# A change to a kernel

A Trainium2 kernel in raw Bass. Each change is traced through the code before it is run; then its result is given, and at the end why.

## The inputs

From the reference program:

~~~python
D_MODEL = 1024
BATCH = 1
SEQ = 512
DEPTH = 1
CTX_LEN = 256
GRID_W = 64
N_MOD = 6
POOL_WINDOWS = (2, 4, 8, 16)
N_POOL_GROUPS = len(POOL_WINDOWS)
POOL_GROUP_DIM = D_MODEL // 8
D_POOL = N_POOL_GROUPS * POOL_GROUP_DIM
HEAD_DIM = 64
N_HEADS = D_MODEL // HEAD_DIM
D_RWKV = N_HEADS * HEAD_DIM
N_DIR = 2
LORA_W = 64
LORA_A = 64
LORA_G = 128
SHORT_CONV = 3
D_CONV = 3 * D_RWKV + N_DIR * LORA_W + N_DIR * LORA_A + LORA_G
N_BRANCHES = 2
D_IN = D_POOL + D_CONV + N_BRANCHES * D_MODEL
GN_EPS = 64e-5
RMS_EPS = 1e-6
DECAY_OFFSET = 0.5
N_GROUPS = 4
EXPERTS_PER_GROUP = 8
N_EXPERTS = N_GROUPS * EXPERTS_PER_GROUP
TOP_K = 2
D_EXPERT = D_MODEL // 4
kernel_name = 'hybrid_pool_rwkv7_hmoe_dit'
_drawn_inputs = setup_inputs
def setup_inputs(seed: int = 0) -> dict:
    key = jax.random.key(seed)
    ks = iter(jax.random.split(key, 40))
    L = DEPTH
    def nrm(shape, scale):
        return jax.random.normal(next(ks), shape, jnp.float32) * scale
    conv_base = jnp.array([0.25, 0.5, 0.25], jnp.float32)[None, :, None]
    return {
        'x': nrm((BATCH, SEQ, D_MODEL), 1.0),
        'c': nrm((BATCH, D_MODEL), 1.0),
        'ctx': nrm((BATCH, CTX_LEN, D_MODEL), 1.0),
        'c_ctx': nrm((D_MODEL,), 1.0),
        'ada_w': nrm((L, D_MODEL, N_MOD * D_MODEL), 0.5 * D_MODEL ** -0.5),
        'ada_b': nrm((L, N_MOD * D_MODEL), 0.02),
        'norm_gains': 1.0 + nrm((L, 4, D_MODEL), 0.05),
        'w_in': nrm((L, D_MODEL, D_IN), D_MODEL ** -0.5),
        'conv_w': conv_base + nrm((L, SHORT_CONV, D_CONV), 0.05),
        'pool_w': nrm((L, N_POOL_GROUPS, POOL_GROUP_DIM, POOL_GROUP_DIM), POOL_GROUP_DIM ** -0.5),
        'pool_scale': 1.0 + nrm((L, D_POOL), 0.05),
        'pool_proj': nrm((L, D_POOL, D_MODEL), D_POOL ** -0.5),
        'w0': jax.random.uniform(next(ks), (L, N_DIR, D_RWKV), jnp.float32, -6.0, 0.0),
        'w2': nrm((L, N_DIR, LORA_W, D_RWKV), 0.1),
        'a0': nrm((L, N_DIR, D_RWKV), 0.5),
        'a2': nrm((L, N_DIR, LORA_A, D_RWKV), 0.1),
        'g2': nrm((L, LORA_G, D_RWKV), LORA_G ** -0.5),
        'k_k': 0.85 + nrm((L, D_RWKV), 0.05),
        'k_a': 1.0 + nrm((L, D_RWKV), 0.05),
        'r_k': nrm((L, N_HEADS, HEAD_DIM), 0.1),
        'lnx_w': 1.0 + nrm((L, D_RWKV), 0.05),
        'lnx_b': nrm((L, D_RWKV), 0.02),
        'rwkv_proj': nrm((L, D_RWKV, D_MODEL), D_RWKV ** -0.5),
        'w_out': nrm((L, D_MODEL, D_MODEL), D_MODEL ** -0.5),
        'router_group_w': nrm((L, D_MODEL, N_GROUPS), D_MODEL ** -0.5),
        'router_group_b': nrm((L, N_GROUPS), 0.01),
        'router_expert_w': nrm((L, D_MODEL, N_EXPERTS), D_MODEL ** -0.5),
        'router_expert_b': nrm((L, N_EXPERTS), 0.01),
        'expert_w_gate': nrm((L, N_EXPERTS, D_MODEL, D_EXPERT), D_MODEL ** -0.5),
        'expert_w_up': nrm((L, N_EXPERTS, D_MODEL, D_EXPERT), D_MODEL ** -0.5),
        'expert_w_down': nrm((L, N_EXPERTS, D_EXPERT, D_MODEL), D_EXPERT ** -0.5),
    }
def setup_inputs(seed=0):
    import zlib
    import numpy as np
    out = dict(_drawn_inputs(seed))
    spreads = {}
    factors = {'lnx_b': 3.52}
    for name, (base, spread) in spreads.items():
        noise = np.random.default_rng([zlib.crc32(name.encode()), seed]).standard_normal(out[name].shape)
        drawn = base * np.exp(spread * noise) if base else spread * noise
        out[name] = __import__('jax').numpy.asarray(drawn.astype(out[name].dtype))
    for name, factor in factors.items():
        out[name] = (out[name] * factor).astype(out[name].dtype)
    return out
~~~

## The kernel

This version passes the check below. Parts that the changes do not touch are left out, as marked.

~~~python
from contextlib import ExitStack
import concourse.bass as bass
import numpy as np
from concourse import mybir
F32 = mybir.dt.float32
U32 = mybir.dt.uint32
I32 = mybir.dt.int32
ALU = mybir.AluOpType
ACT = mybir.ActivationFunctionType
AX = mybir.AxisListType
ds = bass.ds
P = 128
D = 1024
KT = D // P
SEQ, CTX = 512, 256
# ... lines 16 to 20 left out
GRID_W = 64
WINDOWS = (2, 4, 8, 16)
NG, EPG, NE = 4, 8, 32
# ... lines 24 to 46 left out
def pool_table():
    rows = SEQ // GRID_W
# ... lines 49 to 58 left out
def flat(ap, at, n):
    names = "abcdefg"[:len(ap.shape)]
    return ap.rearrange(f"{' '.join(names)} -> ({' '.join(names)})")[ds(at, n)]
class Order:
    def __init__(self, sem, names):
        self.sem, self.names = sem, names
        self.at = {n: k + 1 + len(names) for k, n in enumerate(names)}
# ... lines 66 to 72 left out
    def value(self, name, i=0, back=0):
        return i * len(self.names) + (self.at[name] - back * len(self.names))
def begin(nc, g, I, lr_w, lr_loaded):
    NT, NF, H = TOK // P, 2 * D // 512, 32
    with ExitStack() as ctx:
        sb = lambda n, s, d=F32: ctx.enter_context(nc.sbuf_tensor(n, s, d))
        sem = lambda n: ctx.enter_context(nc.semaphore(n))
        xs, st = g["space"].rearrange("p (t n) -> p t n", n=D), sb("x_stat", [P, 4, NT])
        spare = g["bonus"][:, :, :].rearrange("p k t -> p (k t)")
        xn, sq = spare[:, 0:2 * D].rearrange("p (u n) -> p u n", u=2), spare[:, 2 * D:3 * D]
        rows = spare[:, 3 * D:4 * D].rearrange("p (q n) -> p q n", q=NF // 2)
# ... lines 84 to 88 left out
        pt = ctx.enter_context(nc.psum_tensor("mod_pt", [P, 2, 4, P], F32))
        x_loaded, w_loaded = [sem(f"x_loaded{t}") for t in range(NT)], [sem(f"ada_first{n}") for n in range(NF)]
        c_loaded, small = sem("c_loaded"), sem("small")
        sig_s, lhs_s, summed, meaned, root_s, normed, turned, raw_s = (sem(f"bg_{n}") for n in ("sig", "lhs", "summed", "meaned", "root", "normed", "turned", "raw"))
        mod_s, rows_s, cols_s, ready = sem("bg_mod"), sem("bg_rows"), sem("bg_cols"), sem("bg_ready")
        hT, mod = g["hT"], g["mod"]
        with nc.Block() as block:
            @block.sync
            def _(sp):
                sp.dma_start(cvec[:, :, :], I["cvecs"]).then_inc(c_loaded, 16)
                for t in range(NT):
                    src = I["ctx"][t * P:t * P + P, :] if t < CTX // P else I["x"][(t - 2) * P:(t - 1) * P, :]
                    sp.dma_start(xs[:, t, :], src).then_inc(x_loaded[t], 16)
                sp.dma_start(g["masks"][:, :, :], I["masks"]).then_inc(small, 16)
                sp.dma_start(g["chan"][:, :], I["chan"]).then_inc(small, 16)
                sp.dma_start(bias[:, :], I["ada_b"][:, 0:2 * D]).then_inc(small, 16)
                for n in range(NF):
                    sp.dma_start(w[:, n, :, :], I["ada_w"][n]).then_inc(w_loaded[n], 16)
                sp.dma_start(lr_w[:, :, :, :], I["w_lr"]).then_inc(lr_loaded, 16)
# ... lines 108 to 129 left out
            def _(dve):
# ... lines 131 to 147 left out
                for q in range(NF // 2):
                    dve.wait_ge(cols_s, q + 1)
                    for h in range(2):
                        for v in range(2):
                            at = 2 * H * h + H * v
# ... lines 153 to 187 left out
def low_rank_inputs(nc, g, I, w, wl, first_loads):
    with ExitStack() as ctx:
        sb = lambda n, s, d=F32: ctx.enter_context(nc.sbuf_tensor(n, s, d))
        sem = lambda n: ctx.enter_context(nc.semaphore(n))
# ... lines 192 to 197 left out
            def _(sp):
                first_loads(sp)
            @block.tensor
            def _(pe):
                pe.wait_ge(wl, 16)
                for j in range(3):
                    for part, (a, n) in enumerate(((CTX, SEQ), (0, CTX))):
                        if j == 2 and part == 1:
                            continue
                        for k in range(KT):
                            last = pe.matmul(ps[j][part][:, 0:n], w[:, j, k, :], hT[:, k, a:a + n], start=(k == 0), stop=(k == KT - 1))
                    last.then_inc(mm, 1)
            @block.vector
            def _(dve):
                for j in range(3):
                    dve.wait_ge(mm, j + 1)
                    tap = lambda q: chan[:, 16 + 3 * j + q:17 + 3 * j + q]
                    for part, (a, n) in enumerate(((CTX, SEQ), (0, CTX))):
                        if j == 2 and part == 1:
                            continue
                        s = ps[j][part]
                        dve.tensor_scalar(y[:, j, a:a + n], s[:, 0:n], tap(1), None, ALU.mult)
                        dve.drain()
                        dve.scalar_tensor_tensor(out=y[:, j, a + 1:a + n], in0=s[:, 0:n - 1], scalar=tap(0), in1=y[:, j, a + 1:a + n], op0=ALU.mult, op1=ALU.add)
                        dve.drain()
                        dve.scalar_tensor_tensor(out=y[:, j, a:a + n - 1], in0=s[:, 1:n], scalar=tap(2), in1=y[:, j, a:a + n - 1], op0=ALU.mult, op1=ALU.add)
                        dve.drain()
                    dve.drain().then_inc(cv, 1)
                dve.tensor_copy(xa[:, :], y[:, 1, :])
            @block.scalar
            def _(act):
                act.wait_ge(cv, 1)
                act.activation(xw[:, :], y[:, 0, :], ACT.Tanh)
                act.wait_ge(cv, 3)
                act.activation(xg[:, :], y[:, 2, CTX:TOK], ACT.Sigmoid)
def prepare_buffers(nc, ctx):
    sb = lambda n, s: ctx.enter_context(nc.sbuf_tensor(n, s, F32))
    return sb("pr_w", [P, 2, PREPW]), sb("pr_par", [P, 2, NPAR]), [ctx.enter_context(nc.semaphore(f"pr_wl{u}")) for u in range(2)]
def prepare(nc, g, I, w, par, wload):
    with ExitStack() as ctx:
        sb = lambda n, s, d=F32: ctx.enter_context(nc.sbuf_tensor(n, s, d))
        sem = lambda n: ctx.enter_context(nc.semaphore(n))
# ... lines 240 to 262 left out
        stored = [sem("pr_st0"), sem("pr_st1")]
# ... lines 264 to 273 left out
        def body(u):
            return w[:, u, :].rearrange("p (j n) -> p j n", n=P), lambda q: par[:, u, q:q + 1]
        with nc.Block() as block:
            @block.sync
            def _(sp):
# ... lines 279 to 281 left out
                def store(m, mt):
                    sp.wait_ge(dve_s, dve_o.value("conv_v", m))
                    sp.dma_start(g["v_dram"].rearrange("c p m t -> p c (m t)")[:, :, ds(mt, C)],
                                 v[:, :].rearrange("p (c t) -> p c t", t=C)).then_inc(vstored, 16)
# ... lines 286 to 411 left out
            def _(pool):
                pool_o.start(pool)
                with pool.Fori(0, KT // 2) as i:
                    for u in range(2):
                        m = i * 2 + u
                        rate = rates[:, u, :, :]
                        pool.wait_ge(dve_s, dve_o.value("kraw", m))
                        for d in range(2):
                            pool.wait_ge(act_s, act_o.value(f"sig_a{d}", m))
                            pool.tensor_tensor(kd[:, d, :], rate[:, d, :], k_ka[:, :], ALU.mult)
                            pool.drain()
                            pool_o.done(f"kd{d}", pool.tensor_tensor(kd[:, d, :], kd[:, d, :], k_rest[:, :], ALU.add))
# ... lines 424 to 512 left out
def recurrence(nc, g):
    Q = KT // 2
    OWN = (slice(0, HD), slice(HD, P))
# ... lines 516 to 540 left out
    with ExitStack() as ctx:
        sem = lambda nm: ctx.enter_context(nc.semaphore(nm))
        sb = lambda nm, s: ctx.enter_context(nc.sbuf_tensor(f"rc_{nm}", [P, 2] + s, F32))
# ... lines 544 to 560 left out
        def slot(stage, i, d):
            return bank[:, unit_at[(stage, i, d)] % 4, :, :]
        with nc.Block() as block:
            @block.sync
            def _(sp):
                NY = P * KT * C
# ... lines 567 to 573 left out
                def store(i):
                    sp.wait_ge(dve_s, dve_at[("Y", i, 0)])
                    at = (chunk_of(0, i) - CTX_CHUNKS) * NY
                    sp.dma_start(g["y_chunks"][0:1, at:at + NY].rearrange("a (p n) -> (a p) n", p=P),
                                 yc[i % 2][:, :, :, :].rearrange("p q s t -> p (q s t)")).then_inc(y_stored[i % 2], 16)
# ... lines 579 to 597 left out
            def _(pe):
# ... lines 599 to 611 left out
                def operands(i, part):
# ... lines 613 to 615 left out
                    for j in range(Q):
                        p = part % 2 * Q + j
                        for b in range(2):
                            at = OWN[b]
# ... lines 620 to 627 left out
                def state_products(i, d):
                    u, w = i % 2, 2 * C if i >= CTX_CHUNKS else C
                    out = begin("P", i, d)
                    to = lambda q, s, b: out[OWN[b], q // 2, (q % 2 * 2 + s) * P:(q % 2 * 2 + s) * P + w]
# ... lines 632 to 642 left out
                def across(stage, i, d, lhs, rhs, there):
                    out = begin(stage, i, d)
                    for q in range(Q):
                        for s in range(2):
                            for b in range(2):
                                at, to, k = (OWN[s], OWN[b], s) if there else (OWN[b], OWN[s], b)
# ... lines 649 to 754 left out
            def _(act):
                act.wait_ge(g["u_made"], SEQ // P)
                act.activation(g["u"][:, SEQ // P - 1, :], bank[:, 3, 0, :], ACT.Copy).then_inc(g["u_read"], 1)
                for s, i, d in UNITS:
# ... lines 759 to 763 left out
                    if s == "Z":
                        w, at = 2 * C if i >= CTX_CHUNKS else C, d % 2 * Q
# ... lines 766 to 813 left out
            def _(dve):
# ... lines 815 to 818 left out
                for s, i, d in by_dve:
# ... lines 820 to 824 left out
                    if s == "T1":
# ... lines 826 to 828 left out
                        for side in range(2):
                            at = OWN[side]
# ... lines 831 to 855 left out
def pool_buffers(nc, ctx):
    sb = lambda n, s: ctx.enter_context(nc.sbuf_tensor(n, s, F32))
    space = sb("pl_w_box", [P, KT * D])
    return {"space": space, "pw": sb("pl_pw", [P, 4, P]), "box": space[:, :].rearrange("p (j t n) -> p j t n", j=4, n=SEQ),
            "w_out": space[:, :].rearrange("p (k n) -> p k n", k=KT), "pw_loaded": ctx.enter_context(nc.semaphore("pl_pw_loaded")),
            "boxed": [ctx.enter_context(nc.semaphore(f"pl_box{j}")) for j in range(4)]}
def read_out(nc, g, I, ry, py, merged, pb, later, next_loads):
    with ExitStack() as ctx:
        sb = lambda n, s, d=F32: ctx.enter_context(nc.sbuf_tensor(n, s, d))
        sem = lambda n: ctx.enter_context(nc.semaphore(n))
        NT = SEQ // P
# ... lines 867 to 879 left out
        gate, gated = sem("ro_gates"), sem("ro_gated")
        chan = g["chan"]
        N = 2 * KT
        with nc.Block() as block:
            @block.sync
            def _(sp):
                box = lambda j: sp.dma_start(pb["box"][:, j, :, :], I["pool_box"][j]).then_inc(pb["boxed"][j], 16)
                box(0)
                sp.dma_start(y0[:, :, :, :].rearrange("p c k t -> p c (k t)"),
                             g["y_chunks"][0:1, :].rearrange("a (c p n) -> (a p) c n", c=LAT_CHUNKS, p=P)).then_inc(y_loaded, 16)
                sp.dma_start(pb["pw"][:, :, :], I["pool_w"]).then_inc(pb["pw_loaded"], 16)
                sp.dma_start(g2[:, :], I["g2"]).then_inc(loaded, 16)
                for j in range(1, 4):
                    box(j)
                next_loads(sp)
            @block.tensor
            def _(pe):
# ... lines 897 to 910 left out
                for j in range(N + 5):
# ... lines 912 to 925 left out
                    if j >= 6 and j % 2 == 0:
# ... lines 927 to 931 left out
                        pe.matmul(gates[:, :], g2[:, k * P:k * P + P], g["xg"][:, :], start=True, stop=True).then_inc(gate, 1)
            @block.scalar
            def _(act):
                def read_pool(n):
                    j = n // 2
                    act.wait_ge(pool_made, n + 1)
                    if n % 2 == 0:
                        act.activation(diff[:, j, :], pooled[:, :], ACT.Copy).then_inc(pool_read, 1)
                    else:
                        act.activation(py[:, j, :], pooled[:, :], ACT.Copy, scale=chan[:, 41 + j:42 + j]).then_inc(pool_read, 1)
                read_pool(0)
                for j in range(N + 2):
# ... lines 944 to 948 left out
                    if j >= 2:
                        t = j - 2
                        if t % 2 == 1:
# ... lines 952 to 958 left out
                            act.activation(two, two, ACT.Exp, scale=-0.5).then_inc(rs_s, 2)
# ... lines 960 to 962 left out
            def _(dve):
                dve.tensor_scalar(b2[:, :], chan[:, 33:41], 2.0, None, ALU.mult)
                for j in range(N + 5):
# ... lines 966 to 968 left out
                    if j >= 5:
# ... lines 970 to 973 left out
                        if t % 2 == 1:
# ... lines 975 to 983 left out
                            dve.wait_ge(gate, k + 1)
                            dve.tensor_tensor(out, out, gates[:, :], ALU.mult).then_inc(gated, 1)
MG = 2 * KT + 4 + KT
def merge_buffers(nc, ctx):
    return ctx.enter_context(nc.sbuf_tensor("mg_w", [P, 2, MG, P], F32)), [ctx.enter_context(nc.semaphore(f"mg_loaded{u}")) for u in range(2)]
def merge(nc, g, I, py, ry, merged, w, loaded, next_loads):
    NR, HK = 4 * D // 512, KT // 2
    with ExitStack() as ctx:
        sb = lambda n, s, d=F32: ctx.enter_context(nc.sbuf_tensor(n, s, d))
        sem = lambda n: ctx.enter_context(nc.semaphore(n))
        sig = sb("mg_sig", [P, 2, 2, SEQ])
        acc, brow = sb("mg_acc", [P, 2, 512]), sb("mg_brow", [1, 2, 512])
# ... lines 996 to 1002 left out
        with nc.Block() as block:
# ... lines 1004 to 1026 left out
            def _(pe):
                def rest(n, bank):
                    pe.wait_ge(half_read, 2 * n + 2)
                    pe.matmul(bank[0:32, :], g["mask"]("ones")[:, 0:32], acc[:, n % 2, :], start=True, stop=True).then_inc(row_s, 1)
                for m in range(KT):
# ... lines 1032 to 1037 left out
                    for j, (name, w0, n, src) in enumerate((("gp", 0, KT, None), ("gr", KT, KT, None), ("pp", 2 * KT, 4, py), ("rp", 2 * KT + 4, KT, ry))):
# ... lines 1039 to 1042 left out
                            rhs = hT[:, k, CTX:TOK] if src is None else src[:, k, :]
                            last = pe.matmul(ps[u][j][:, :], w[:, u, w0 + k, :], rhs, start=(k == 0), stop=(k == n - 1))
# ... lines 1045 to 1054 stand in the diff
                    u = m % 2
                    if m >= 2:
                        act.wait_ge(merged_s, m - 1)
                    for k, name in enumerate(("gp", "gr")):
                        act.wait_ge(made[name], m + 1)
                        act.activation(sig[:, u, k, :], ps[u][k][:, :], ACT.Sigmoid).then_inc(opened, 1)
# ... lines 1061 to 1090 left out
def project_out(nc, g, I, merged, x1, logits, w, w_loaded, ew, wl):
    NT = SEQ // P
    with ExitStack() as ctx:
        sb = lambda n, s, d=F32: ctx.enter_context(nc.sbuf_tensor(n, s, d))
        sem = lambda n: ctx.enter_context(nc.semaphore(n))
        spare = g["bonus"][:, :, :].rearrange("p k t -> p (k t)")
        rows, sq = spare[:, 0:3 * D].rearrange("p (a n) -> p a n", a=3), spare[:, 3 * D:4 * D]
# ... lines 1098 to 1103 left out
        pt = ctx.enter_context(nc.psum_tensor("po_pt", [P, KT, P], F32))
# ... lines 1105 to 1110 left out
        with nc.Block() as block:
            @block.sync
            def _(sp):
                sp.dma_start(rw[:, :, :], I["router_w"]).then_inc(loaded, 16)
                sp.dma_start(rb[:, :], I["router_b"]).then_inc(loaded, 16)
                sp.dma_start(rows[:, :, :].rearrange("p a n -> p (a n)"), g["mod_rows"][:, 0:3 * D].to_broadcast([P, 3 * D])).then_inc(loaded, 16)
                for j in range(2):
                    sp.dma_start(gains[:, j, :], I["gains"][j:j + 1, :].to_broadcast([P, D])).then_inc(loaded, 16)
                for t in range(NT):
                    sp.dma_start(x1[:, t, :], I["x"][t * P:t * P + P, :]).then_inc(xload, 16)
                for u in range(EARLY):
                    load_expert(sp, I, ew[u], wl[u], u * P * EXPERT_W)
                for t in range(NT):
                    sp.wait_ge(dve_x, t + 1)
                    sp.dma_start(g["x1_dram"][t * P:t * P + P, :], x1[:, t, :]).then_inc(x1st, 16)
                    sp.wait_ge(dve_f, t + 1)
                    sp.dma_start(g["f_dram"][t * P:t * P + P, :], f[:, t % 2, :]).then_inc(fst[t % 2], 16)
                for u in range(2):
                    sp.wait_ge(fst[u], NT // 2 * 16)
                sp.wait_ge(x1st, NT * 16)
# ... lines 1131 to 1161 left out
            def _(act):
                for t in range(NT):
                    act.wait_ge(pe_m, t + 1)
                    act.activation(sq[:, :], ps[t % 2][:, :], ACT.Square, accum_out=st[:, t, 0:1])
                    act.drain().then_inc(act_sum, 1)
                    act.wait_ge(dve_mean, 2 * t + 1)
                    act.activation(st[:, t, 2:3], st[:, t, 1:2], ACT.Sqrt).then_inc(act_root, 1)
                    act.wait_ge(dve_x, t + 1)
                    act.activation(sq[:, :], x1[:, t, :], ACT.Square, accum_out=st[:, t, 4:5])
                    act.drain().then_inc(act_sum, 1)
                    act.wait_ge(dve_mean, 2 * t + 2)
                    act.activation(st[:, t, 6:7], st[:, t, 5:6], ACT.Sqrt).then_inc(act_root, 1)
                    act.wait_ge(pe_t, t + 1)
                    if t >= 2:
                        act.wait_ge(pe_l, t - 1)
                    act.activation(fT[:, t % 2, :, :], pt[:, :, :], ACT.Copy).then_inc(act_fT, 1)
            @block.vector
            def _(dve):
# ... lines 1180 to 1184 left out
                for t in range(NT):
# ... lines 1186 to 1204 left out
                    dve.tensor_tensor(ft, ft, rows[:, 1, :], ALU.add).then_inc(dve_f, 1)
                dve.wait_ge(pe_l, NT)
                dve.tensor_copy(logits[:, :, :], pl[:, :, 0:36])
PAIRS = NE // 2
FIXED, BIG, ROW_BLOCK = 6, 96, 32
HALF = (NE - FIXED) // 2
SPILL = 16
# ... lines 1212 to 1219 stand in the diff
        sb = lambda n, s, d=F32: ctx.enter_context(nc.sbuf_tensor(n, s, d))
        sem = lambda n: ctx.enter_context(nc.semaphore(n))
# ... lines 1222 to 1227 left out
        span = lambda j, n=1: late[:, j * NT * NE:(j + n) * NT * NE]
        by_token = lambda x: x.rearrange("p (t e) -> p t e", e=NE)
# ... lines 1230 to 1232 left out
        rev, warm = sb("rt_rev", [P, 8]), sb("rt_warm", [P, 1])
        base, cap, over, above, incl, ones, cnt, away = (sb(f"rt_c{j}", [P, NE]) for j in range(8))
# ... lines 1235 to 1251 stand in the diff
        with nc.Block() as block:
            @block.sync
            def _(sp):
                for u in range(EARLY, FIXED):
                    load_expert(sp, I, ew[u], wl[u], u * P * EXPERT_W)
            @block.gpsimd
            def _(pool):
# ... lines 1259 to 1265 stand in the diff
                line(spill_n[:, :], [[1, SPILL]], 0)
                line(first_row[:, :], [[P, TILES + 1]], 0)
                line(row_n[:, :], [[1, P]], -P)
                pool.memset(cap[:, 0:FIXED], float(P // 2))
                pool.memset(ones[:, :], 1.0)
# ... lines 1271 to 1277 stand in the diff
                act.activation(eg[:, :, :], tg[:, :, :], ACT.Exp).then_inc(ex_done, 1)
                act.wait_ge(ex, 2)
                act.activation(e2[:, :, :], mb[:, :, :], ACT.Exp).then_inc(ex_done, 1)
                act.activation(warm[:, :], g["small"][:, 1:2], ACT.Sigmoid)
            @block.tensor
            def _(pe):
                pe.wait_ge(both_ready, 1)
                every = lambda x, t0, t1: x[:, t0:t1, :].rearrange("p t e -> p (t e)")
                pe.matmul(every(totals, 0, NT), g["mask"]("ones"), every(both, 0, NT), start=True, stop=True).then_inc(pref, 1)
                pe.matmul(every(ps, 0, NT), g["mask"]("before"), every(both, 0, NT), start=True, stop=False)
                for t in range(1, NT):
                    last = pe.matmul(every(ps, t, NT), g["mask"]("ones"), every(both, 0, NT - t), start=False, stop=(t == NT - 1))
# ... lines 1290 to 1296 stand in the diff
                def tt(o, a, b, op):
# ... lines 1298 to 1335 left out
                gate = lambda j: R["gate"][:, j, :].unsqueeze(2)
# ... lines 1337 to 1374 left out
                red(slot[:, :, :].rearrange("p j t -> p (j t)").unsqueeze(2), place, ALU.add)
                flat_slot = slot[:, :, :].rearrange("p j t -> p (j t)")
                tt(reached, flat_slot.unsqueeze(2).to_broadcast([P, 2 * NT, TILES + 1]), first_row[:, :].unsqueeze(1).to_broadcast([P, 2 * NT, TILES + 1]), ALU.is_ge)
# ... lines 1378 to 1385 stand in the diff
                tt(cmp, cmp, eid[:, :].unsqueeze(1).to_broadcast([P, NR, NR]), ALU.mult)
# ... lines 1387 to 1394 stand in the diff
                dve.tensor_copy(R["spill_expert"][:, :], ovq[:, :])
                dve.tensor_copy(R["spill_tiles"][:, :], incl[:, NE - 1:NE])
def load_expert(sp, I, place, sem_, at):
    up, dn = place
    n = KT * 2 * FE
    src = flat(I["w_experts"], at, P * EXPERT_W).rearrange("(p n) -> p n", p=P)
    sp.dma_start(up, src[:, 0:n]).then_inc(sem_, 16)
    sp.dma_start(dn, src[:, n:EXPERT_W]).then_inc(sem_, 16)
def experts(nc, g, I, R, ew, wl, xe, small, out):
    NT = SEQ // P
    with ExitStack() as ctx:
        sb = lambda n, s, d=F32: ctx.enter_context(nc.sbuf_tensor(n, s, d))
        sem = lambda n: ctx.enter_context(nc.semaphore(n))
        spare = g["hT"][:, :, :].rearrange("p k t -> p (k t)")
# ... lines 1409 to 1420 stand in the diff
        got, sq = [units[2 * t:2 * t + 2] for t in range(NT)], units[2 * NT]
        x1, acc = (ew[u][0].rearrange("p (t n) -> p t n", t=NT) for u in (6, 1))
        gt, gain = (ew[6][1][:, q * D:(q + 1) * D] for q in range(2))
        y_spill = got[0][0]
# ... lines 1425 to 1439 left out
        def copy_xT(act, v):
# ... lines 1441 to 1456 stand in the diff
            for k in range(KT):
# ... lines 1458 to 1464 left out
        o = {n: sem(f"sp_{n}") for n in ("idx",) + steps}
        spilled = sem("sp_spilled")
        loaded, gathered, stored = sem("sp_w"), sem("sp_gathered"), sem("sp_stored")
        def spill(eng, body):
            count = eng.value_load(R["spill_tiles"][0:1, 0:1], min_val=0, max_val=SPILL)
            with eng.Fori(0, SPILL) as i:
# ... lines 1471 to 1477 stand in the diff
                for n in range(FIXED, NE):
                    r = n // 2 - FIXED // 2
                    rank = NE - FIXED - 1 - r if n % 2 else r
                    if n >= WSLOTS:
                        sp.wait_ge(s["down"], (n - WSLOTS) // 2 + 1)
                    else:
                        for v in range(2):
                            sp.wait_ge(g["gathered"][v], 16)
                    e = sp.value_load(R["order"][0:1, rank:rank + 1], min_val=0, max_val=NE - 1)
                    load_expert(sp, I, ew[n % WSLOTS], wl[n % WSLOTS], sp.snap(e * NWE))
                sp.wait_ge(s["down"], PAIRS - 2)
# ... lines 1489 to 1509 stand in the diff
                sp.wait_ge(combined, NT * 16)
            @block.gpsimd
# ... lines 1512 to 1522 stand in the diff
                    keep(p)
                pool.sem_inc(o["turned"], 1)
                def body(i):
                    tile = pool.snap(i + PAIRS)
# ... lines 1527 to 1546 stand in the diff
                    pe.wait_ge(g["gathered"][p % 2], (p // 2 + 1) * 16)
                    turn(pe, p % 2).then_inc(s["turned"], 1)
# ... lines 1549 to 1588 left out
                def body(i):
                    pe.wait_ge(gathered, (i + 1) * 16)
# ... lines 1591 to 1597 left out
                    pe.wait_ge(s["y"], PAIRS)
# ... lines 1599 to 1601 left out
            def _(act):
# ... lines 1603 to 1607 left out
                    sigmoid(act, p % 2).then_inc(s["sig"], 1)
                def rows(p):
# ... lines 1610 to 1616 stand in the diff
                    xt(p + 1)
                    if p < FIXED // 2:
                        rows(p)
                for p in range(FIXED // 2, PAIRS):
                    if p + 1 < PAIRS:
# ... lines 1622 to 1624 left out
                    if p + 1 == PAIRS:
                        act.activation(st[:, 0, 3:4], g["small"][:, 1:2], ACT.Sqrt)
                    rows(p)
                def body(i):
                    act.wait_ge(o["turned"], i + 2)
                    copy_xT(act, 0).then_inc(o["xT"], 1)
# ... lines 1631 to 1650 stand in the diff
                def make_h(p):
                    dve.wait_ge(s["sig"], p + 1)
                    hidden(dve, p % 2).then_inc(s["h"], 1)
                make_h(0)
                for p in range(PAIRS):
# ... lines 1656 to 1659 left out
                def body(i):
# ... lines 1661 to 1663 left out
                    copy_hT(dve, 0).then_inc(o["hT"], 1)
                spill(dve, body)
# ... lines 1666 to 1674 stand in the diff
                        add(t + 1)
                    dve.wait_ge(root_s, t + 1)
                    dve.reciprocal(st[:, t, 2:3], st[:, t, 1:2])
                    dve.drain()
                    dve.scalar_tensor_tensor(out=acc[:, t, :], in0=acc[:, t, :], scalar=st[:, t, 2:3], in1=gt, op0=ALU.mult, op1=ALU.mult)
                    dve.drain()
                    dve.tensor_tensor(acc[:, t, :], acc[:, t, :], x1[:, t, :], ALU.add).then_inc(out_s, 1)
# ... lines 1682 to 1725 left out
def program(nc, I, out):
    with ExitStack() as ctx:
        sb = lambda n, s, d=F32: ctx.enter_context(nc.sbuf_tensor(n, s, d))
        dram = lambda n, s, d=F32: nc.dram_tensor(n, s, d, kind="Internal").ap()
# ... lines 1730 to 1732 left out
        g["noted"] = {e: ctx.enter_context(nc.semaphore(f"noted_{e}")) for e in ("pool", "sp")}
# ... lines 1734 to 1746 left out
        g["wp_loaded"], g["u_made"], g["u_read"] = (ctx.enter_context(nc.semaphore(n)) for n in ("wp_loaded", "u_made", "u_read"))
# ... lines 1748 to 1751 left out
        g["gn_eps"] = g["small"][:, 0:1]
        mean_w = sb("mean_w", [P, P])
# ... lines 1754 to 1761 stand in the diff
            pr_w, pr_par, pr_loaded = prepare_buffers(nc, inner)
            def load_prepare(sp):
# ... lines 1764 to 1766 left out
            with ExitStack() as low:
                lr_w, lr_loaded = low.enter_context(nc.sbuf_tensor("lr_w", [P, 3, KT, P], F32)), low.enter_context(nc.semaphore("lr_loaded"))
# ... lines 1769 to 1773 left out
        with ExitStack() as mixers:
            msb = lambda n, s, d=F32: mixers.enter_context(nc.sbuf_tensor(n, s, d))
# ... lines 1776 to 1783 left out
            w_out, w_out_loaded = pb["w_out"], mixers.enter_context(nc.semaphore("w_out_loaded"))
# ... lines 1785 to 1788 left out
            line = lambda t: t[:, :, :].rearrange("p a b -> p (a b)")
            NU, ND = KT * 2 * FE, 2 * D
            spare, left = w_merge[:, :, :, :].rearrange("p u m n -> p (u m n)"), pb["space"][:, :]
            ew = [(line(ry), line(py)), (spare[:, 0:NU], spare[:, NU:NU + ND]), (g["space"][:, 0:NU], g["space"][:, NU:NU + ND])]
            wl = [mixers.enter_context(nc.semaphore(f"ex_w{u}")) for u in range(WSLOTS)]
            project_out(nc, g, I, merged, x1, logits, w_out, w_out_loaded, ew, wl)
            top = msb("ex_top", [P, NU + ND])
# ... lines 1796 to 1802 stand in the diff
            xe = line(g["hT"])[:, 0:2 * D].rearrange("p (v n) -> p v n", v=2)
            route(nc, g, I, logits, R, ew, wl, xe)
            experts(nc, g, I, R, ew, wl, xe, small, out)
# ... lines 1806 to 1815 left out
~~~

## The check

Each version is built for the chip and then run in the instruction-level simulator with its race detector on. The run must end, and the outputs must be finite and agree with the reference within bounds. A version can fail by a data race, a semaphore race, a deadlock, NaN or inf, wrong values, a read of memory that it has not written, or a refusal by the build. The simulator fills memory that was never written with NaN and refuses most reads of bytes that still belong to an earlier tile.

## Change 1, to the kernel above

~~~diff
--- before.py
+++ after.py
@@ -1045,10 +1045,6 @@
                         last.then_inc(made[name], 1)
                 pe.wait_ge(merged_s, KT - 1)
                 rest(KT - 1, ps[0][0])
-            @block.gpsimd
-            def _(pool):
-                for at in range(PAIRS * P, TILES * P, SEQ):
-                    pool.dma_start(g["y_dram"][at:at + SEQ, :], I["x"]).then_inc(g["y_set"], 16)
             @block.scalar
             def _(act):
                 for m in range(KT):
@@ -1212,8 +1208,13 @@
 TILES = PAIRS + SPILL
 WSLOTS, EARLY = 7, 3
 EXPERT_W = KT * 2 * FE + 2 * D
+NO_TOKEN = 4096
 def gather_tokens(pool, g, rows, list_):
-    return pool.indirect_dma_start(out=rows, out_offset=None, in_=g["f_dram"], in_offset=bass.IndirectOffsetOnAxis(ap=list_, axis=0))
+    return pool.indirect_dma_start(out=rows, out_offset=None, in_=g["f_dram"], in_offset=bass.IndirectOffsetOnAxis(ap=list_, axis=0),
+                                   bounds_check=SEQ - 1, oob_is_err=False)
+def scatter_rows(pool, g, rows, list_):
+    return pool.indirect_dma_start(out=g["y_dram"], out_offset=bass.IndirectOffsetOnAxis(ap=list_, axis=0), in_=rows, in_offset=None,
+                                   bounds_check=2 * SEQ - 1, oob_is_err=False)
 def route(nc, g, I, logits, R, ew, wl, xe):
     NT, NR = SEQ // P, NE - FIXED
     with ExitStack() as ctx:
@@ -1235,17 +1236,18 @@
         key, rank, down, up, eid, tie, seq = (sb(f"rt_r{j}", [P, NR]) for j in range(7))
         above4 = span(6).rearrange("p (e t) -> p e t", t=NT)
         ovq, spill_n = sb("rt_ovq", [P, SPILL]), sb("rt_spill_n", [P, SPILL])
-        tokid, slot, tile_n, at = sb("rt_tokid", [P, 2, NT]), sb("rt_slot", [P, 2, NT]), sb("rt_tile_n", [P, 2 * NT, 1]), sb("rt_at", [P, 2 * NT])
+        tokid, slot, tile_n, at = sb("rt_tokid", [P, 2, 2 * NT]), sb("rt_slot", [P, 2, NT]), sb("rt_tile_n", [P, 2 * NT, 1]), sb("rt_at", [P, 2 * NT])
         first_row, row_n = span(8)[:, 0:TILES + 1], span(7)
         spare = g["hT"][:, :, :].rearrange("p k t -> p (k t)")
         row_hot = spare[:, 0:2 * NT * P].rearrange("p (q n) -> p q n", n=P)
         reached = spare[:, 1024:1024 + 2 * NT * (TILES + 1)].rearrange("p (q n) -> p q n", n=TILES + 1)
         tile_hot = spare[:, 1536:1536 + 2 * NT * TILES].rearrange("p (q n) -> p q n", n=TILES)
         cmp = spare[:, 2048:2048 + NR * NR].rearrange("p (a b) -> p a b", a=NR)
-        cmp_spill = spare[:, 3072:3072 + SPILL * NE].rearrange("p (a b) -> p a b", a=SPILL)
+        cmp_spill = spare[:, 2048:2048 + SPILL * NE].rearrange("p (a b) -> p a b", a=SPILL)
+        entries = spare[:, 2816:2816 + 2 * NT * 3 * TILES].rearrange("p (q l n) -> p q l n", l=3, n=TILES)
         ps = ctx.enter_context(nc.psum_tensor("rt_ps", [P, NT, NE], F32))
         totals = ctx.enter_context(nc.psum_tensor("rt_totals", [P, NT, NE], F32))
-        pt = ctx.enter_context(nc.psum_tensor("rt_pt", [P, TILES], F32))
+        pt = ctx.enter_context(nc.psum_tensor("rt_pt", [P, 3, TILES], F32))
         ex, ex_done, cst, both_ready, pref = sem("rt_exp_in"), sem("rt_exp"), sem("rt_cst"), sem("rt_both"), sem("rt_prefix")
         hot, listed, tok_s = sem("rt_hot"), sem("rt_listed"), sem("rt_tok")
         X = AX.X
@@ -1259,7 +1261,8 @@
                 line = lambda t, pattern, base_, channel=0: pool.iota(t, pattern, base=base_, channel_multiplier=channel, allow_small_or_imprecise_dtypes=True)
                 line(rev[:, :], [[-1, 8]], 8)
                 line(base[:, 0:FIXED], [[P // 2, FIXED]], 0)
-                line(tokid[:, :, :], [[0, 2], [P, NT]], 0, 1)
+                line(tokid[:, 0, :].rearrange("p (j t) -> p j t", j=2), [[0, 2], [P, NT]], -NO_TOKEN, 1)
+                line(tokid[:, 1, :].rearrange("p (j t) -> p j t", j=2), [[SEQ, 2], [P, NT]], -NO_TOKEN, 1)
                 line(eid[:, :], [[1, NR]], FIXED)
                 line(tie[:, :], [[-1, NR]], NR)
                 line(seq[:, :], [[1, NR]], 0)
@@ -1271,7 +1274,7 @@
                 pool.drain().then_inc(cst, 1)
                 pool.wait_ge(tok_s, 1)
                 for p in range(2):
-                    gather_tokens(pool, g, xe[:, p, :], R["tok"][:, p:p + 1]).then_inc(g["gathered"][p], 16)
+                    gather_tokens(pool, g, xe[:, p, :], R["lists"][:, 0, p:p + 1]).then_inc(g["gathered"][p], 16)
             @block.scalar
             def _(act):
                 act.wait_ge(ex, 1)
@@ -1290,7 +1293,7 @@
                 last.then_inc(pref, 1)
                 pe.wait_ge(hot, 1)
                 for q in range(2 * NT):
-                    last = pe.matmul(pt[:, :], row_hot[:, q, :], tile_hot[:, q, :], start=(q == 0), stop=(q == 2 * NT - 1))
+                    last = pe.matmul(pt[:, :, :].rearrange("p l n -> p (l n)"), row_hot[:, q, :], entries[:, q, :, :].rearrange("p l n -> p (l n)"), start=(q == 0), stop=(q == 2 * NT - 1))
                 last.then_inc(listed, 1)
             @block.vector
             def _(dve):
@@ -1378,8 +1381,8 @@
                 dve.tensor_tensor(tile_hot, reached[:, :, 0:TILES], reached[:, :, 1:TILES + 1], ALU.subtract)
                 red(tile_n[:, :, :], reached, ALU.add)
                 dve.scalar_tensor_tensor(out=at[:, :], in0=tile_n[:, :, :].rearrange("p q a -> p (q a)"), scalar=float(-P), in1=flat_slot, op0=ALU.mult, op1=ALU.add)
-                dve.tensor_tensor(tile_hot, tile_hot, tokid[:, :, :].rearrange("p j t -> p (j t)").unsqueeze(2).to_broadcast([P, 2 * NT, TILES]), ALU.mult)
-                dve.drain()
+                for l, value in enumerate((tokid[:, 0, :], tokid[:, 1, :], R["gate"][:, :, :].rearrange("p j t -> p (j t)"))):
+                    dve.tensor_tensor(entries[:, :, l, :], tile_hot, value.unsqueeze(2).to_broadcast([P, 2 * NT, TILES]), ALU.mult)
                 tt(row_hot, at[:, :].unsqueeze(2).to_broadcast([P, 2 * NT, P]), row_n[:, :].unsqueeze(1).to_broadcast([P, 2 * NT, P]), ALU.is_equal)
                 dve.drain().then_inc(hot, 1)
                 tt(cmp, rank[:, :].unsqueeze(1).to_broadcast([P, NR, NR]), seq[:, :].unsqueeze(2).to_broadcast([P, NR, NR]), ALU.is_equal)
@@ -1387,8 +1390,8 @@
                 red(key[:, :].unsqueeze(2), cmp, ALU.add)
                 dve.tensor_copy(R["order"][:, :], key[:, :])
                 dve.wait_ge(listed, 1)
-                dve.tensor_copy(R["tok"][:, :], pt[:, :]).then_inc(tok_s, 1)
-                dve.tensor_copy(R["slot"][:, :, :], slot[:, :, :])
+                dve.tensor_scalar(R["lists"][:, :, :], pt[:, 0:2, :], float(NO_TOKEN), None, ALU.add).then_inc(tok_s, 1)
+                dve.tensor_copy(R["row_gate"][:, :], pt[:, 2, :])
                 tt(cmp_spill, incl[:, :].unsqueeze(1).to_broadcast([P, SPILL, NE]), spill_n[:, :].unsqueeze(2).to_broadcast([P, SPILL, NE]), ALU.is_le)
                 red(ovq[:, :].unsqueeze(2), cmp_spill, ALU.add)
                 ts(ovq[:, :], ovq[:, :], float(NE - 1), None, ALU.min)
@@ -1409,12 +1412,12 @@
         xT = spare[:, 2 * D:4 * D].rearrange("p (v k n) -> p v k n", v=2, k=KT)
         y, sg, h = (small[n].rearrange("p (v n) -> p v n", v=2) for n in ("y", "sig", "h"))
         hT = small["hT"].rearrange("p (v k n) -> p v k n", v=2, k=2)
-        idx = sb("ex_idx", [P, 1, 1], U32)
+        idx, idx_gate = sb("ex_idx", [P, 2, 1], U32), sb("ex_idx_gate", [P, 1])
         p_x = ctx.enter_context(nc.psum_tensor("ex_px", [P, KT, P], F32))
         p_gu = [ctx.enter_context(nc.psum_tensor(f"ex_pgu{u}", [P, 2 * FE], F32)) for u in range(2)]
         p_h = [ctx.enter_context(nc.psum_tensor(f"ex_ph{u}", [P, 2, P], F32)) for u in range(2)]
         p_y = ctx.enter_context(nc.psum_tensor("ex_py", [P, D], F32))
-        NWE, NYE = P * EXPERT_W, P * D
+        NWE = P * EXPERT_W
         up = lambda u: ew[u][0].rearrange("p (k n) -> p k n", k=KT)
         dn = lambda u: ew[u][1].rearrange("p (k n) -> p k n", k=2)
         units = [part[:, q * D:(q + 1) * D] for u in (4, 5) for part in ew[u] for q in range(part.shape[1] // D)]
@@ -1441,16 +1444,14 @@
             return act.activation(xT[:, v, :, :], p_x[:, :, :], ACT.Copy)
         def sigmoid(act, v):
             return act.activation(sg[:, v, :], p_gu[v][:, 0:FE], ACT.Sigmoid)
-        def copy_y(act, to):
-            return act.activation(to, p_y[:, :], ACT.Copy)
+        def copy_y(act, to, gate):
+            return act.activation(to, p_y[:, :], ACT.Copy, scale=gate)
         def hidden(dve, v):
             dve.tensor_tensor(sg[:, v, :], sg[:, v, :], p_gu[v][:, 0:FE], ALU.mult)
             dve.drain()
             return dve.tensor_tensor(h[:, v, :], sg[:, v, :], p_gu[v][:, FE:2 * FE], ALU.mult)
         def copy_hT(dve, v):
             return dve.tensor_copy(hT[:, v, :, :], p_h[v][:, :, :])
-        def store(eng, rows, at, sem_):
-            eng.dma_start(flat(g["y_dram"], at, NYE).rearrange("(p n) -> p n", p=P), rows).then_inc(sem_, 16)
         s = {n: sem(f"ex_{n}") for n in steps}
         yst = [sem(f"ex_y{v}_stored") for v in range(2)]
         def gate_up_one(pe):
@@ -1471,7 +1472,7 @@
                 with eng.If(count > i):
                     body(i)
         vec_loaded, gath, combined = sem("cb_loaded"), [sem(f"cb_g{t}") for t in range(NT)], sem("cb_stored")
-        scaled_s, acc_s, root_s, out_s = (sem(f"cb_{n}") for n in ("scaled", "acc", "root", "out"))
+        acc_s, root_s, out_s = (sem(f"cb_{n}") for n in ("acc", "root", "out"))
         with nc.Block() as block:
             @block.sync
             def _(sp):
@@ -1489,21 +1490,21 @@
                 sp.dma_start(gt, g["mod_rows"][:, 3 * D:4 * D].to_broadcast([P, D])).then_inc(vec_loaded, 16)
                 sp.dma_start(gain, I["gains"][2:3, :].to_broadcast([P, D])).then_inc(vec_loaded, 16)
                 sp.dma_start(x1, g["x1_dram"].rearrange("(t p) n -> p t n", p=P)).then_inc(vec_loaded, 16)
-                sp.wait_ge(g["y_set"], SPILL * P // SEQ * 16)
                 sp.sem_inc(o["down"], 1)
                 def body(i):
                     sp.wait_ge(s["down"], PAIRS)
                     e = sp.value_load(R["spill_expert"][0:1, ds(i, 1)], min_val=0, max_val=NE - 1)
                     at = sp.snap(e * NWE)
-                    at_y = sp.snap(i * NYE + PAIRS * NYE)
                     sp.wait_ge(o["down"], i + 1)
                     load_expert(sp, I, ew[0], loaded, at)
-                    sp.wait_ge(o["y"], i + 1)
-                    store(sp, y_spill, at_y, stored)
-                    sp.wait_ge(stored, i * 16 + 16)
                     sp.sem_inc(g["noted"]["sp"], 1)
                 spill(sp, body)
-                sp.sem_inc(spilled, 1)
+                for v in range(2):
+                    sp.wait_ge(yst[v], PAIRS // 2 * 16)
+                sp.wait_ge(spilled, 1)
+                for t in range(NT):
+                    for j in range(2):
+                        sp.dma_start(got[t][j], g["y_dram"][j * SEQ + t * P:j * SEQ + t * P + P, :]).then_inc(gath[t], 16)
                 for t in range(NT):
                     sp.wait_ge(out_s, t + 1)
                     sp.dma_start(out[0, t * P:t * P + P, :], acc[:, t, :]).then_inc(combined, 16)
@@ -1512,11 +1513,11 @@
             def _(pool):
                 def fetch(p):
                     pool.wait_ge(s["turned"], p - 1)
-                    gather_tokens(pool, g, xe[:, p % 2, :], R["tok"][:, p:p + 1]).then_inc(g["gathered"][p % 2], 16)
+                    gather_tokens(pool, g, xe[:, p % 2, :], R["lists"][:, 0, p:p + 1]).then_inc(g["gathered"][p % 2], 16)
                 fetch(2)
                 def keep(p):
                     pool.wait_ge(s["y"], p + 1)
-                    store(pool, y[:, p % 2, :], p * NYE, yst[p % 2])
+                    scatter_rows(pool, g, y[:, p % 2, :], R["lists"][:, 1, p:p + 1]).then_inc(yst[p % 2], 16)
                 for p in range(PAIRS - 2):
                     if p + 3 < PAIRS:
                         fetch(p + 3)
@@ -1527,20 +1528,21 @@
                     pool.wait_ge(s["turned"], PAIRS)
                     pool.wait_ge(o["turned"], i + 1)
                     pool.sem_inc(g["noted"]["pool"], 1)
-                    pool.tensor_copy(idx[:, 0, :], R["tok"][:, ds(tile, 1)]).then_inc(o["idx"], 1)
+                    pool.tensor_copy(idx_gate[:, :], R["row_gate"][:, ds(tile, 1)])
+                    pool.tensor_copy(idx[:, :, :], R["lists"][:, :, ds(tile, 1)])
+                    pool.drain().then_inc(o["idx"], 1)
                     pool.wait_ge(o["idx"], i + 1)
                     pool.sem_inc(g["noted"]["pool"], 1)
                     gather_tokens(pool, g, xe[:, 0, :], idx[:, 0, 0:1]).then_inc(gathered, 16)
-                spill(pool, body)
+                    pool.wait_ge(o["y"], i + 1)
+                    pool.sem_inc(g["noted"]["pool"], 1)
+                    scatter_rows(pool, g, y_spill, idx[:, 1, 0:1]).then_inc(stored, 16)
+                    pool.wait_ge(stored, i * 16 + 16)
+                    pool.sem_inc(g["noted"]["pool"], 1)
                 keep(PAIRS - 2)
                 keep(PAIRS - 1)
-                for v in range(2):
-                    pool.wait_ge(yst[v], PAIRS // 2 * 16)
-                pool.wait_ge(spilled, 1)
-                for t in range(NT):
-                    for j in range(2):
-                        pool.indirect_dma_start(out=got[t][j], out_offset=None, in_=g["y_dram"],
-                                                in_offset=bass.IndirectOffsetOnAxis(ap=R["slot"][:, j, t:t + 1], axis=0)).then_inc(gath[t], 16)
+                spill(pool, body)
+                pool.sem_inc(spilled, 1)
             @block.tensor
             def _(pe):
                 def turn_tokens(p):
@@ -1610,7 +1612,7 @@
                     act.wait_ge(s["down"], p + 1)
                     if p >= 2:
                         act.wait_ge(yst[p % 2], p // 2 * 16)
-                    copy_y(act, y[:, p % 2, :]).then_inc(s["y"], 1)
+                    copy_y(act, y[:, p % 2, :], R["row_gate"][:, p:p + 1]).then_inc(s["y"], 1)
                 xt(0)
                 for p in range(FIXED // 2 + 1):
                     sig(p)
@@ -1631,20 +1633,14 @@
                     act.wait_ge(o["gu"], i + 1)
                     sigmoid(act, 0).then_inc(o["sig"], 1)
                     act.wait_ge(o["down"], i + 2)
-                    copy_y(act, y_spill).then_inc(o["y"], 1)
+                    copy_y(act, y_spill, idx_gate[:, 0:1]).then_inc(o["y"], 1)
                 spill(act, body)
-                def scale(t):
-                    act.wait_ge(gath[t], 32)
-                    act.activation(got[t][0], got[t][0], ACT.Copy, scale=R["gate"][:, 0, t:t + 1]).then_inc(scaled_s, 1)
                 def root(t):
                     act.wait_ge(acc_s, t + 1)
                     act.activation(sq, acc[:, t, :], ACT.Square, accum_out=st[:, t, 0:1])
                     act.drain()
                     act.activation(st[:, t, 1:2], st[:, t, 0:1], ACT.Sqrt, scale=1.0 / D, bias=g["small"][:, 1:2]).then_inc(root_s, 1)
-                scale(0)
                 for t in range(NT):
-                    if t + 1 < NT:
-                        scale(t + 1)
                     root(t)
             @block.vector
             def _(dve):
@@ -1666,9 +1662,8 @@
                 dve.wait_ge(vec_loaded, 48)
                 dve.tensor_tensor(gt, gt, gain, ALU.mult)
                 def add(t):
-                    dve.wait_ge(scaled_s, t + 1)
                     dve.wait_ge(gath[t], 32)
-                    dve.scalar_tensor_tensor(out=acc[:, t, :], in0=got[t][1], scalar=R["gate"][:, 1, t:t + 1], in1=got[t][0], op0=ALU.mult, op1=ALU.add).then_inc(acc_s, 1)
+                    dve.tensor_tensor(acc[:, t, :], got[t][0], got[t][1], ALU.add).then_inc(acc_s, 1)
                 add(0)
                 for t in range(NT):
                     if t + 1 < NT:
@@ -1754,8 +1749,7 @@
         g["mean_w"] = mean_w[:, :]
         g["f_dram"] = dram("f_rows", [SEQ, D])
         g["x1_dram"] = dram("x1_rows", [SEQ, D])
-        g["y_dram"] = dram("y_rows", [TILES * P, D])
-        g["y_set"] = ctx.enter_context(nc.semaphore("y_set"))
+        g["y_dram"] = dram("y_rows", [2 * SEQ, D])
         with ExitStack() as inner:
             g["xw"] = inner.enter_context(nc.sbuf_tensor("xw_sb", [P, TOK], F32))
             g["xa"] = inner.enter_context(nc.sbuf_tensor("xa_sb", [P, TOK], F32))
@@ -1796,7 +1790,7 @@
             ew += [(left[:, 0:NU], left[:, NU:NU + ND]), (line(g["bonus"]), line(g["hT"])[:, SEQ * KT:]), (top[:, 0:NU], top[:, NU:NU + ND])]
             ew += [(line(merged), line(g["masks"])[:, len(LATE_MASKS) * P:])]
             small = {"y": left[:, NU + ND:], "sig": spare[:, NU + ND:NU + ND + 2 * FE], "h": spare[:, NU + ND + 2 * FE:], "hT": line(pb["pw"])}
-            R = {"slot": msb("slot", [P, 2, SEQ // P], U32), "gate": msb("gate", [P, 2, SEQ // P]), "tok": msb("tok", [P, TILES], U32),
+            R = {"gate": msb("gate", [P, 2, SEQ // P]), "lists": msb("lists", [P, 2, TILES], U32), "row_gate": msb("row_gate", [P, TILES]),
                  "order": msb("order", [P, NE - FIXED], I32),
                  "spill_expert": msb("spill_expert", [P, SPILL], I32), "spill_tiles": msb("spill_tiles", [P, 1], I32)}
             g["gathered"] = [mixers.enter_context(nc.semaphore(f"ex_gathered{v}")) for v in range(2)]
~~~

### Trace

1. The hunks in order.
- merge: the gpsimd fill of `y_dram` rows and its `y_set` increments go.
- Helpers: `gather_tokens` gains a bounds check of 511. `scatter_rows` is new, with a check of 1023. `NO_TOKEN` is 4096.
- route buffers: `tokid` becomes [P,2,8], `cmp_spill` moves to 2048, `entries` is new at 2816, and `pt` becomes [P,3,32].
- route pool: two iotas fill `tokid`, and the gathers read `R["lists"]`.
- route PE: the rhs becomes `entries[:, q]`.
- route DVE: three products replace one product and a drain. `lists` and `row_gate` are evacuated from `pt`.
- experts: `idx` is widened and `idx_gate` added. `copy_y` takes a gate and `store` goes. `scaled_s` goes.
- experts sp: `y_set` and the spill store go. It now waits `yst` and `spilled`, then loads `got`.
- experts pool: scatters replace stores, and the spill comes after the last `keep`.
- act and dve: gating moves into `copy_y`, and `add` becomes a plain sum.
- program: `y_dram` is [1024, D]. `R` loses `slot` and `tok` and gains `lists` and `row_gate`.

2. The fill and its wait. `y_set` was waited only by the removed `sp.wait_ge(g["y_set"], ...)`, as far as printed. Its allocation goes as well. This closes.

3. List values. Slot (j,t) on partition p carries `-4096 + 128t + p` for the gather and `-4096 + 512j + 128t + p` for the scatter. One-hot sums plus 4096 give tokens 0..511 and destinations 0..1023. An empty row sums to 0 and yields 4096, beyond 511 and 1023. With `oob_is_err=False` it is skipped. The layout (j t) matches `flat_slot` and `R["gate"]` flattened. Values of at most 4096 are exact in fp32.

4. Does a skipped gather row leave NaN in `xe`? `xe` is floats 0..2047 of `hT`. `row_hot` covers 0..1023, `reached` 1024..1287 and `tile_hot` 1536..1791. The rest holds the `x1` rows that `project_out` left in `hT`. All of it is finite as far as printed. The empty row's result is scaled by gate 0 and then not scattered, so it reaches no output.

5. Overlaps in `spare`. `cmp` is 2048..2723 (26·26=676). `cmp_spill` is 2048..2559. `entries` is 2816 + 8·3·32 = 3584, below the 4096 where expert 4's down weights begin. `cmp` is last read by `red(key...)`, before `cmp_spill` is written. `entries` is read by PE before `listed`. The gathers into `xe` follow `tok_s`, which follows `listed`. The new `pt` is 96 fp32, 384 bytes, within one bank. These close.

6. The drain in route DVE. The sequence after the change is:
`dve.tensor_tensor(tile_hot, ...)`
`red(tile_n, ...)`
`dve.scalar_tensor_tensor(out=at[:, :], ...)`
three `dve.tensor_tensor(entries[:, :, l, :], tile_hot, ...)`
`tt(row_hot, at[:, :]...)`
`dve.drain().then_inc(hot, 1)`.
The old text had `dve.drain()` between the `at` write and `tt(row_hot, at ...)`. Who now orders that write with that read?

7. Could `tt` drain first? Its body is left out. `tt(reached, ...)` is followed at once by `dve.tensor_tensor(tile_hot, reached...)`, and `red(key...)` by `dve.tensor_copy(R["order"]..., key)`. Both are dependent pairs with no drain printed, so these helpers drain after their operation. A leading drain as well would make the old explicit drain superfluous: `tile_hot` already had the later `drain().then_inc(hot)`. The old drain therefore served `at`. It points to a `tt` without a leading drain.

8. For `tile_hot`, the trailing drain of `red(tile_n...)` stands between its write and the products, so that read closes. For `at`, only three undrained products stand between, with no semaphore. The Trainium skill's VectorE page says the engine's own pipeline flush does not make a same-engine read-after-write safe. The page also says that one intervening DVE operation removed the stale read in its measurement, so silicon might return right values here. A race detector that asks for a drain or semaphore finds neither. The passing code drains before dependent reads at every printed site on the Vector engine, for example `dve.reciprocal(...)`, `dve.drain()`, then the use. So `at` against `row_hot` is an unordered pair.

9. `R["gate"]` is now read in route. It is written in left-out lines before 1374, since no later printed line writes it. Whether a drain follows it there is not visible, but the later `tt` and `red` calls drain before the products.

10. Main scatters. `keep(0)` waits `s["y"]` 1 and raises `yst[0]` to 16. `keep(1)` raises `yst[1]`. Act at p=2 waits `yst[0]` 16, and at p=15 waits `yst[1]` 112. The last value is 128 on each, which sp waits. Scatters p and p+1 may be in flight together, but their destinations are distinct rows of `y_dram`. A detector that took the whole tensor as the target would object; the printed lines do not decide that.

11. Spill, i=0. Pool waits `o["turned"]` 1 (its own increment), writes `idx_gate` and `idx`, drains, raises `o["idx"]` to 1, then gathers. PE waits `gathered` 16. Act waits `o["turned"]` 2 and later `o["down"]` 2, then raises `o["y"]`. Pool waits `o["y"]` 1, scatters, and waits `stored` 16. For i=1, `idx` and `idx_gate` are rewritten only after that wait in Pool's own order, and `y_spill` too, because PE's next step needs the next gather. At i=15 `stored` is waited at 256. sp loads weights after `o["down"]` i+1 without needing pool's step i. No cycle appears, and putting `keep(14)` and `keep(15)` first depends only on the main phase.

12. Combine. sp waits 128 on both `yst` and 1 on `spilled`, then raises `gath[t]` to 32. Pool raises `spilled` after its last `stored` wait. `y_spill` is `got[0][0]`, refilled only then. Every token's two destinations are scattered, so all 1024 rows are written if spill capacity holds. `copy_y` takes a [P,1] fp32 scale, which is legal on ScalarE. GpSimd copies touch only SBUF, never `pt`.

13. Weighing. Protocols, counts and indices hold. The fault met first is in route: `at` is written and then read by `tt(row_hot...)` with the separating drain gone, on every schedule. Doubt remains over the hidden `tt` and over whether three intervening operations satisfy the detector. Overlapping scatters are a second, weaker suspicion of the same kind. The forecast is a data race.

Verdict before the run: it fails with a data race (chance of passing: 36 in 100).

### Result

The version failed with a data race.

~~~text
RaceCondition: Single-core race (core 0)
READ(rt_at) without proper synchronization with prior op WRITE(rt_at) which is DVE instruction #904, but this READ is only synchronized with DVE instructions through #903.
Prior Instruction I-12721 : DVE TensorScalarPtr out=[dt.float32@rt_at_set:[[8, 128], [1, 8]]] in=[dt.float32@rt_tile_n_set:[[8, 128], [1, 8]], -128, dt.float32@rt_slot_set:[[8, 128], [1, 8]]] op0=AluOpType.mult reverse0=False op1=AluOpType.add reverse1=False apply_transpose=False is_tensor_scalar_addr=False is_scalar_tensor_tensor=True is_tensor_tensor_scan=False negate_second_output=False 
Current Instruction I-12725 : DVE TensorTensor out=[dt.float32@hT_set:[[6144, 128], [1, 1024]]] in=[dt.float32@rt_at_set:[[8, 128], [1, 8], [0, 128]], dt.float32@masks_sb_set+1280:[[2432, 128], [0, 8], [1, 128]]] op=AluOpType.is_equal 
~~~

## Trying a fix

Steps 6 and 8 found it. The prior write of `rt_at`, DVE instruction #904, is the `scalar_tensor_tensor` into `at`; the current read, I-12725, is `tt(row_hot, ...)`, synchronized only through #903. The drain must return between them; placed after the three products, it stands directly before the read.

~~~diff
--- before.py
+++ after.py
@@ -1384,4 +1384,5 @@
                 for l, value in enumerate((tokid[:, 0, :], tokid[:, 1, :], R["gate"][:, :, :].rearrange("p j t -> p (j t)"))):
                     dve.tensor_tensor(entries[:, :, l, :], tile_hot, value.unsqueeze(2).to_broadcast([P, 2 * NT, TILES]), ALU.mult)
+                dve.drain()
                 tt(row_hot, at[:, :].unsqueeze(2).to_broadcast([P, 2 * NT, P]), row_n[:, :].unsqueeze(1).to_broadcast([P, 2 * NT, P]), ALU.is_equal)
                 dve.drain().then_inc(hot, 1)
~~~

The drain completes `at` and all three products before `tt(row_hot, ...)` reads `at`, and no semaphore count changes. The risk is a second fault that this one hid: the scatters into `y_dram` in flight together, the spill handshakes with `idx` and `idx_gate`, or semaphore updates of `yst` and `spilled` near the rearranged pool loop. Those parts had not been reached, so passing is somewhat more likely than not. Chance of passing: 60 in 100.

The patched version passed the check.

The run confirms that one `dve.drain()` orders the `at` write before `tt(row_hot, ...)` and that no second fault stops the check; the patched version was not run on a chip. The patch cures the fault and keeps the whole change. A drain directly after the `at` write would order that pair as well.

## Why change 1 failed

The rule comes from the message: a DVE read needs synchronization that covers the earlier DVE write, and queue order alone does not count. Before the change, the `dve.drain()` after the `tile_hot` product gave that cover; it went together with the product.

Harm on a chip is unclear. The measurement that step 8 cites had one intervening DVE operation, and here there are three. It is no guarantee, and no chip run of this code is given.

The trace in hindsight. The forecast was right, and step 8 decided it.

Step 8's sentence "The passing code drains before dependent reads at every printed site" rests in part on the inference of step 7: no drain is printed between `red(key[:, :]...)` and `dve.tensor_copy(R["order"][:, :], key[:, :])`, so that drain has to stand in the left-out body of `red`.

Step 7 inferred the helpers' trailing drains from their call sites, since the bodies are left out; the message's "through #903" fits that `tt` has no leading drain. Step 9 also rested on left-out lines.

The result settles that three intervening operations do not satisfy the checker. Step 10's scatters, which may be in flight together, remain in the patched version, so the check accepts them; that settles nothing for the chip.

To carry over. When an edit to a Vector engine sequence removes a drain, list at least every write before it that is still read after it, not only the buffer the edited line touched; here the drain also covered `at`, and intervening operations did not replace it for the checker.
